# A change to a kernel

A Trainium2 kernel in raw Bass. Each change is traced through the code before it is run; then its result is given, and at the end why.

## The inputs

From the reference program:

~~~python
D_MODEL = 1024
BATCH = 1
SEQ = 2048
DEPTH = 1
HEAD_DIM = 64
ROPE_THETA = 10000.0
RMS_EPS = 1e-6
NEG_INF = -1e30
DIL_PAIRS = ((128, 1), (512, 4), (2048, 16))
DIL_HEADS = 4
DIL_TOTAL_HEADS = len(DIL_PAIRS) * DIL_HEADS
DIL_W = DIL_TOTAL_HEADS * HEAD_DIM
DIL_BLOCK = 64
SWA_Q_HEADS = 8
SWA_KV_HEADS = 2
SWA_WINDOW = 128
SWA_BLOCK = 128
SWA_QW = SWA_Q_HEADS * HEAD_DIM
SWA_KVW = SWA_KV_HEADS * HEAD_DIM
N_BRANCHES = 2
IN_SPLITS = tuple(int(v) for v in np.cumsum([DIL_W, DIL_W, DIL_W, SWA_QW, SWA_KVW, SWA_KVW, D_MODEL]))
IN_WIDTH = 3 * DIL_W + SWA_QW + 2 * SWA_KVW + N_BRANCHES * D_MODEL
MOE_GROUPS = 4
EXPERTS_PER_GROUP = 8
N_EXPERTS = MOE_GROUPS * EXPERTS_PER_GROUP
TOP_K = 2
D_EXPERT = 512
MOE_BLOCK = 128
N_MOD = 6
kernel_name = 'hybrid_dilated_swa_hmoe_adaln_encoder'
_drawn_inputs = setup_inputs
def setup_inputs(seed: int = 0) -> dict:
    key = jax.random.key(seed)
    ks = jax.random.split(key, 20)
    f32 = jnp.float32
    nrm = lambda k, shape, fan: jax.random.normal(k, shape, f32) * (fan ** -0.5)
    L, D = DEPTH, D_MODEL
    return {
        'x': jax.random.normal(ks[0], (BATCH, SEQ, D), f32),
        'c': jax.random.normal(ks[1], (BATCH, D), f32),
        'positions': jnp.broadcast_to(jnp.arange(SEQ, dtype=jnp.int32), (BATCH, SEQ)),
        'w_ada': nrm(ks[2], (L, D, N_MOD * D), D),
        'b_ada': 0.02 * jax.random.normal(ks[3], (L, N_MOD * D), f32),
        'g_mix': 1.0 + 0.05 * jax.random.normal(ks[4], (L, D), f32),
        'w_in': nrm(ks[5], (L, D, IN_WIDTH), D),
        'sink_logits': jax.random.normal(ks[6], (L, SWA_Q_HEADS), f32),
        'w_branch_a': nrm(ks[7], (L, DIL_HEADS * HEAD_DIM, D), DIL_HEADS * HEAD_DIM),
        'w_branch_b': nrm(ks[8], (L, SWA_QW, D), SWA_QW),
        'w_out': nrm(ks[9], (L, D, D), D),
        'g_ffn': 1.0 + 0.05 * jax.random.normal(ks[10], (L, D), f32),
        'w_group': nrm(ks[11], (L, D, MOE_GROUPS), D),
        'b_group': 0.01 * jax.random.normal(ks[12], (L, MOE_GROUPS), f32),
        'w_route': nrm(ks[13], (L, D, N_EXPERTS), D),
        'b_route': 0.01 * jax.random.normal(ks[14], (L, N_EXPERTS), f32),
        'w_expert_gate': nrm(ks[15], (L, N_EXPERTS, D, D_EXPERT), D),
        'w_expert_up': nrm(ks[16], (L, N_EXPERTS, D, D_EXPERT), D),
        'w_expert_down': nrm(ks[17], (L, N_EXPERTS, D_EXPERT, D), D_EXPERT),
        'g_final': 1.0 + 0.05 * jax.random.normal(ks[18], (D,), f32),
    }
def setup_inputs(seed=0):
    import zlib
    import numpy as np
    out = dict(_drawn_inputs(seed))
    spreads = {}
    factors = {'sink_logits': 8.0, 'b_group': 3.189, 'b_route': 3.824}
    for name, (base, spread) in spreads.items():
        noise = np.random.default_rng([zlib.crc32(name.encode()), seed]).standard_normal(out[name].shape)
        drawn = base * np.exp(spread * noise) if base else spread * noise
        out[name] = __import__('jax').numpy.asarray(drawn.astype(out[name].dtype))
    for name, factor in factors.items():
        out[name] = (out[name] * factor).astype(out[name].dtype)
    return out
~~~

## The kernel

This version passes the check below. Parts that the changes do not touch are left out, as marked.

~~~python
import numpy as np
import concourse.bass as bass
from concourse import mybir
from contextlib import ExitStack
F32 = mybir.dt.float32
F32R = mybir.dt.float32r
BF16 = mybir.dt.bfloat16
F16 = mybir.dt.float16
I32 = mybir.dt.int32
ALU = mybir.AluOpType
ACT = mybir.ActivationFunctionType
AX = mybir.AxisListType
ds = bass.ds
P = 128
SEQ = 2048
D = 1024
KD = D // P
TT = SEQ // P
HD = 64
# ... lines 20 to 23 left out
SCALE = HD ** -0.5
EPS = 1e-6
# ... lines 26 to 28 left out
E = 32
GROUPS = 4
PER_GROUP = E // GROUPS
DE = 512
KE = DE // P
BLK = 128
MAX_BLOCKS = SEQ * 2 // BLK + E
CHUNK = 512
PAD_ROWS = P
# ... lines 38 to 44 stand in the diff
EARLY, LATER = range(KD // 2), range(KD // 2, KD)
MOD_CHUNKS = N_MOD * D // CHUNK
MOD_HALVES = 2 * FIRST_MOD
WADA = 3
MOD_LOADS = (3, 3, 2, 0)
XBUF = 3
# ... lines 51 to 53 left out
OUT_LOADS = KD // 4
PASSES = 8
PASS_COLS = 384
TILES_PER_GROUP = 2 * TT
PIECE = PASS_COLS // 2
SWA_T0 = 3 * TILES_PER_GROUP
STEPS = 4 * TILES_PER_GROUP
# ... lines 61 to 63 left out
CHUNKS = SEQ // CHUNK
TILES = CHUNK // P
NJOBS = 6
def wait(eng, sem, n):
    if not (isinstance(n, int) and n <= 0):
        eng.wait_ge(sem, n)
class Chain:
    def __init__(self, eng, sem):
        self.eng, self.sem, self.n = eng, sem, 0
    def __call__(self, ins):
        ins.then_inc(self.sem, 1)
        self.n = self.n + 1
        return ins
    def join(self):
        wait(self.eng, self.sem, self.n)
def two_pi_parts():
    rest, parts = 2 * np.pi, []
    for bits in (8, 10, 24):
        scale = 2.0 ** (bits - 1 - np.floor(np.log2(rest)))
        parts.append(float(np.float32(np.floor(rest * scale) / scale)))
# ... lines 84 to 88 left out
def body(nc, A, out, ctx):
# ... lines 90 to 93 left out
    rows_d = dram("mod_rows", [N_MOD, D])
    mT_d = dram("mT_d", [P, KD, SEQ])
    x1_d = dram("x1_d", [SEQ, D])
    h2_d = dram("h2_d", [SEQ + PAD_ROWS // 2, D])
    y_d = dram("y_d", [2 * SEQ + PAD_ROWS, D])
    class Plan:
        def __init__(self, at):
            self.at = at
        def __call__(self, name, shape, dt=F32):
            size = int(np.prod(shape[1:])) * {F32: 4, F32R: 4, I32: 4, BF16: 2, F16: 2}[dt]
            t = nc.alloc_sbuf_tensor_at("sb_" + name, shape, dt, offset=self.at)
            self.at += (size + 31) // 32 * 32
            return t
# ... lines 107 to 196 left out
    tables = Plan(after_hT - KD * SEQ * 4)
    pair_w = tables("pair_w", [P, TT, 2])
# ... lines 199 to 210 left out
    m_in = [m5(f"m_in{c}", [P, KD, P]) for c in range(2)]
    m_hi = [m5(f"m_hi{c}", [P, KD, P], F32R) for c in range(2)]
    m_lo = [m5(f"m_lo{c}", [P, KD, P], F32R) for c in range(2)]
    x_in = [m5(f"x_in{c}", [P, D]) for c in range(2)]
    x1 = [m5(f"x1{c}", [P, D]) for c in range(2)]
    h2 = [m5(f"h2{c}", [P, D]) for c in range(2)]
    h2T = m5("h2T", [P, KD, P])
    sq2 = m5("sq2", [P, D])
    zero_rows = m5("zero_rows", [PAD_ROWS // 2, D])
    w_rt = m5("w_rt", [P, KD, GROUPS + E])
    st2 = m5("st2", [P, 8])
    assert m5.at <= nc.sbuf_usable_end
    m6 = Plan(tables.at + TT * (GROUPS + E) * 4)
# ... lines 224 to 265 left out
    m8 = Plan(tables.at)
    xg = m8("xg", [P, D])
    x_hiT = m8("x_hiT", [P, KD, P], F32R)
    x_loT = m8("x_loT", [P, KD, P], F32R)
    hg = m8("hg", [P, DE])
    h_hiT = m8("h_hiT", [P, KE, P], F32R)
    h_loT = m8("h_loT", [P, KE, P], F32R)
    y_sb = m8("y_sb", [P, D])
    gi = m8("gi", [P, 1], I32)
# ... lines 275 to 298 stand in the diff
    O_ps = ctx.enter_context(nc.psum_tensor("O_ps", [P, 512], F32))
    PS = [bank[0], bank[1], bank[2], S_ps[:, 0, :], S_ps[:, 1, :], E_ps[:, 0, :], E_ps[:, 1, :], O_ps]
    sems = {}
    def sem(name):
        if name not in sems:
            sems[name] = ctx.enter_context(nc.semaphore(name))
        return sems[name]
# ... lines 306 to 325 left out
    def units(g):
        return (0,) if g < 3 else (0, 1)
    def weight_row(n):
        return ((n // TT) % 2) * KD + (n % TT) // 2
    def gu_row(e, part, k):
        return ((e + 1) % 2 * 2 + part) * KD + k
# ... lines 332 to 337 stand in the diff
    def turn_bank(n):
        return PS[(0, 1, 3, 4, 5, 6, 7)[n % TURN_BANKS]][:]
    def late_piece(T):
        return T if isinstance(T, int) and 0 <= T < LATE else None
    def late_due(T, after):
        if isinstance(T, int) and T - after >= KD - 1 and (T - after) % KD == KD - 1 and (T - after) // KD < LATE_CHUNKS:
            return (T - after) // KD
        return None
    def schedule(eng, step):
# ... lines 347 to 349 left out
        def looped(g, first, last, loads):
            with eng.Fori(first // 2, last // 2) as i:
                for c in range(2):
                    step(2 * i + c, c, [g] * 5, loads)
        for g in range(4):
            T0 = g * TILES_PER_GROUP
            end = T0 + TILES_PER_GROUP - 2
# ... lines 357 to 360 left out
            elif g < 3:
                looped(g, T0 + 4, end, True)
            else:
                looped(g, T0 + 4, STEPS - TT - 2, True)
                straight(STEPS - TT - 2)
                straight(STEPS - TT - 1)
                looped(g, STEPS - TT, end, False)
            for T in range(end, T0 + TILES_PER_GROUP):
# ... lines 369 to 376 stand in the diff
    MERGE_STEP = {1: 0, 2: 1, 4: 2, 5: 3}
    JOB_STEP = 2
    def job_of(q, tile, rows):
        m = max(m for m, job in enumerate(JOBS) if any(t == tile and r == rows for t, r, _ in job))
        return NJOBS * q + m + 1
    def job_bank(q, m):
        return (2, 3, 6, 7, 2, 3)[m] if q == 0 else 4 * (m % 2) + 2
    @block.sync
    def _(sp):
# ... lines 386 to 388 left out
        def ada_half(n):
            j, h = n // 2, n % 2
            wait(sp, sem("mod_added"), (KD // 2) * (n - WADA + 1))
            sp.dma_start(wada[n % WADA][:], wv[:, h * (KD // 2):(h + 1) * (KD // 2), j * CHUNK:(j + 1) * CHUNK]).then_inc(sem(f"slot_in{n % WADA}"), 16)
        def x_in_round(q):
            wait(sp, sem("xT_done"), KD * (q - XBUF + 1))
            sp.dma_start(x_round[q % XBUF][:], xv[:, ROUND * q:ROUND * (q + 1), :]).then_inc(sem(f"x_in{q % 2}"), 16)
        def late_in(m):
            wait(sp, sem("late_added"), m - 1)
            j, k = FIRST_MOD + m // KD, m % KD
            sp.dma_start(late_w[m % 2][:].rearrange("p (a n) -> p a n", a=1), wv[:, k:k + 1, j * CHUNK:(j + 1) * CHUNK]).then_inc(sem(f"late_in{m % 2}"), 16)
        def late_offsets_in(i):
            wait(sp, sem("late_rows"), i)
            j = FIRST_MOD + i
            sp.dma_start(late_bias[:], A["b_ada"][0:1, j * CHUNK:(j + 1) * CHUNK]).then_inc(sem("g_in"), 16)
            if j // 2 == 4:
                sp.dma_start(late_gain[:], A["g_ffn"][0:1, (j % 2) * CHUNK:(j % 2 + 1) * CHUNK]).then_inc(sem("g_in"), 16)
# ... lines 406 to 409 left out
        def piece(n, c):
            if not isinstance(n, int) or n >= TT + 2:
                sp.wait_ge(sem("w_lo_ready"), n - 1)
            t = n % TT
            sp.dma_start(w_raw[c][:].rearrange("p (a b m) -> p a b m", a=1, b=1), wq[:, ds(n // TT, 1), ds(t // 2, 1), c * PIECE:(c + 1) * PIECE]).then_inc(sem(f"w_in{c}"), 16)
        sp.dma_start(c_col[:], A["c"].rearrange("a (k p) -> p (a k)", p=P), allow_slow_non_contiguous=True).then_inc(sem("c_in"), 16)
        sp.dma_start(bias_col[:], A["b_ada"][0:1, 0:2 * D].rearrange("a (j p) -> p (a j)", p=P), allow_slow_non_contiguous=True).then_inc(sem("g_in"), 16)
        sp.dma_start(gain_col[:], A["g_mix"][0:1, :].rearrange("a (j p) -> p (a j)", p=P), allow_slow_non_contiguous=True).then_inc(sem("g_in"), 16)
# ... lines 418 to 429 left out
        for h in range(2):
            rows = slice(h * (KD // 2), (h + 1) * (KD // 2))
            sp.dma_start(w_first[:, rows, :].rearrange("p (a k) m -> p a k m", a=1), wq[:, 0:1, rows, :]).then_inc(sem(f"w_in{h}"), 16)
# ... lines 433 to 437 left out
        def step(T, c, gs, loads):
# ... lines 439 to 445 left out
            if g is not None:
                S = T - 3
                s, t = (S // TT) % 2, tile_of(S)
                tok = first_token(g, t)
                for u in units(g):
# ... lines 451 to 459 left out
                    sp.dma_start(dst, src).then_inc(sem(f"o_out{1 - c}{u}"), 16)
# ... lines 461 to 463 left out
        for c in range(2):
            sp.wait_ge(sem(f"o_out{c}0"), 16 * STEPS // 2)
            sp.wait_ge(sem(f"o_out{c}1"), 16 * TILES_PER_GROUP // 2)
        gv = A["w_gb"]
        def gate_piece(tile, j, last_use):
            wait(sp, sem("g_lo_ready"), last_use)
            cols = slice(j * (GATE_COLS // 2), (j + 1) * (GATE_COLS // 2))
            sp.dma_start(g_raw[j][:], gv[ds(tile, 1), :, cols].rearrange("a p m -> (a p) m")).then_inc(sem(f"g_in{j}"), 16)
        odv = o_dil.rearrange("g (t p) m -> p t g m", p=P)
        obv = o_swa.rearrange("(t p) m -> p t m", p=P)
        def merge_in(j):
# ... lines 475 to 477 left out
            sp.dma_start(od[j % 2][:], odv[:, j]).then_inc(sem(f"od_in{j % 2}"), 16)
            sp.dma_start(ob[j % 2][:], obv[:, j]).then_inc(sem(f"od_in{j % 2}"), 16)
# ... lines 480 to 496 left out
        sp.wait_ge(sem("merged"), CHUNKS * KD)
        sp.wait_ge(sem("g_lo_ready"), 2 * CHUNKS * KD)
        def tile_in(t, c):
            sp.dma_start(m_in[c][:], mT_d[:, :, ds(t * P, P)]).then_inc(sem(f"m_in{c}"), 16)
            sp.dma_start(x_in[c][:], xv[:, ds(t, 1), :].rearrange("p a n -> p (a n)")).then_inc(sem(f"x_in{c}"), 16)
        for k in range(KD):
            wait(sp, sem("wo_lo_ready"), k - 3)
            sp.dma_start(wo_raw[k % 4][:], wov[:, k, :]).then_inc(sem(f"slot_in{k % 4}"), 16)
            if k == 0:
                for c in range(2):
                    sp.wait_ge(sem(f"mT_out{c}"), 16 * (CHUNKS * KD // 2 + 1))
                tile_in(0, 0)
            if k == 3:
                sp.wait_ge(sem("rows_out"), 16 * LATE_CHUNKS)
                for n, (t, row) in enumerate(((gt1b, 2), (A2b, 4), (B2b, 3))):
                    sp.dma_start(t[:], rows_d[row:row + 1, :].broadcast_to([P, D])).then_inc(sem("rows_in"), 16)
                sp.dma_start(w_rt[:], A["w_rt"].rearrange("(k p) n -> p k n", p=P)).then_inc(sem("rows_in"), 16)
                sp.wait_ge(sem("zero_rows"), 1)
                sp.dma_start(h2_d[SEQ:SEQ + PAD_ROWS // 2, :], zero_rows[:]).then_inc(sem("pads_out"), 16)
        def tile_out(t, c):
            sp.wait_ge(sem("h2_ready"), t + 1)
            sp.dma_start(x1_d[ds(t * P, P), :], x1[c][:]).then_inc(sem(f"x1_out{c}"), 16)
            sp.dma_start(h2_d[ds(t * P, P), :], h2[c][:]).then_inc(sem(f"x1_out{c}"), 16)
        tile_in(1, 1)
        with sp.Fori(0, TT // 2 - 1) as i:
# ... lines 522 to 532 left out
        sp.sem_inc(sem("h2_stored"), 1)
        sp.wait_ge(sem("logits_ready"), TT)
        sp.dma_start(r_bias[:], A["b_rt"][0:1, :].broadcast_to([P, GROUPS + E])).then_inc(sem("rows_in"), 16)
        wgu_v = A["w_gate_up"].rearrange("e (k p) n -> p e k n", p=P)
        wd_v = A["w_expert_down"].rearrange("a e (k p) n -> p (a e) k n", p=P)
        def gu_piece(e, k, slot):
            sp.dma_start(w_in[slot][:].rearrange("p (a n) -> p a n", a=1), wgu_v[:, ds(e, 1), k, :]).then_inc(sem(f"ring_in{slot}"), 16)
        def dn_piece(e, k, slot):
            sp.dma_start(w_in[slot][:].rearrange("p (a n) -> p a n", a=1), wd_v[:, ds(e, 1), k, :]).then_inc(sem(f"ring_in{slot}"), 16)
        for k in range(KD):
            slot = (k + 2 * RING - KD) % RING
            if k >= RING:
                sp.wait_ge(sem("gu_lo_ready"), k - RING + 1)
            gu_piece(0, k, slot)
        def expert_in(e):
            for j in range(PIECES):
                if j >= RING:
                    sp.wait_ge(sem("gu_lo_ready"), KD * (e + 1) + j - RING + 1)
                elif isinstance(e, int) and e == 0:
                    sp.wait_ge(sem("gu_lo_ready"), KD - RING + j + 1)
                elif j < RING - KE:
                    sp.wait_ge(sem("gu_lo_ready"), KD * e + RING + j + 1)
                else:
                    sp.wait_ge(sem("dn_lo_ready"), KE * e - RING + j + 1)
                if j < KD:
                    gu_piece(e + 1, j, j % RING)
                else:
                    dn_piece(e, j - KD, j % RING)
        expert_in(0)
        with sp.Fori(1, E - 1) as e:
            expert_in(e)
# ... lines 564 to 606 stand in the diff
        ch(nc.gpsimd.memset(ident[:], 0.0))
        ch(nc.gpsimd.memset(ones_col, 1.0))
        ch(nc.gpsimd.memset(eps_col, EPS))
        ch(nc.gpsimd.memset(half_pi, float(np.pi / 2)))
        ch.join()
        nc.gpsimd.affine_select(out=ident[:], in_=ident[:], compare_op=ALU.not_equal, fill=1.0, base=0,
# ... lines 613 to 646 left out
        def scale_rows(q):
            pool.wait_ge(sem("rstd"), q + 1)
            for r in POOL_ROWS[q]:
                row = x_round[q % XBUF][:, r, :]
                nc.gpsimd.tensor_scalar(row, row, rstd1[:, ROUND * q + r:ROUND * q + r + 1], None, ALU.mult).then_inc(sem("xn_pool"), 1)
# ... lines 652 to 655 left out
        for q in range(1, ROUNDS):
            scale_rows(q)
        pool.wait_ge(sem("sumsq"), TT)
# ... lines 659 to 674 left out
        def step(T, c, gs, loads):
            if gs[0] is not None:
                lower_tile(T + 1, 1 - c, gs[0])
            if loads and not (isinstance(T, int) and T + TT >= PASSES * TT):
# ... lines 679 to 685 left out
        with pool.Fori(0, CHUNKS * KD // 2) as i:
            for c in range(2):
                lower_gate(2 * i + c, c)
        def lower_tile_out(t, c):
            pool.wait_ge(sem("m_hi_ready"), t + 1)
            nc.gpsimd.tensor_tensor(m_lo[c][:], m_in[c][:], m_hi[c][:].bitcast(F32), ALU.subtract).then_inc(sem("m_lo_ready"), 1)
# ... lines 692 to 695 left out
        with pool.Fori(1, TT // 2) as i:
# ... lines 697 to 714 left out
        def gather_block(g):
            nc.gpsimd.tensor_copy(gi[:], gather_idx[:, ds(g, 1)]).then_inc(sem("gi_ready"), 1)
            pool.wait_ge(sem("gi_ready"), g + 1)
            pool.sem_inc(sem("row_dmas"), 1)
            nc.gpsimd.indirect_dma_start(xg[:], None, h2_d, bass.IndirectOffsetOnAxis(ap=gi[:, 0:1], axis=0)).then_inc(sem("xg_in"), 16)
        def scatter_block(g):
# ... lines 721 to 723 left out
            pool.sem_inc(sem("row_dmas"), 1)
            nc.gpsimd.indirect_dma_start(y_d, bass.IndirectOffsetOnAxis(ap=si[:, 0:1], axis=0), y_sb[:], None).then_inc(sem("y_out"), 16)
        pool.sem_inc(sem("y_free"), 1)
# ... lines 727 to 731 left out
        with pool.Fori(1, total) as g:
            pool.wait_ge(sem("xgT_done"), g + 2)
            gather_block(g + 2)
            scatter_block(g - 1)
            pool.wait_ge(sem("y_out"), 16 * g)
            pool.sem_inc(sem("y_free"), 1)
        scatter_block(total - 1)
# ... lines 739 to 744 stand in the diff
        nc.scalar.activation(c_sil[:], c_col[:], ACT.Silu).then_inc(sem("c_silu"), 1)
        def raise_tile(T, c, g):
            tok = first_token(g, tile_of(T))
            nc.scalar.activation(h_hi[c][:], hT[:, :, ds(tok, P, step=dilation(g))], ACT.Copy).then_inc(sem("h_hi_ready"), 1)
        def raise_piece(T, c):
            act.wait_ge(sem(f"w_in{c}"), 16 * (T // 2 + 2))
# ... lines 751 to 753 left out
            nc.scalar.activation(w_hi[:, ds(k, 1), c * PIECE:(c + 1) * PIECE], raw, ACT.Copy).then_inc(sem("w_hi_ready"), 1)
        def squares(q):
            act.wait_ge(sem(f"x_in{q % 2}"), 16 * (q // 2 + 1))
            for r in range(ROUND):
                t = ROUND * q + r
                wait(act, sem("sumsq"), t)
                nc.scalar.activation(sq1[:], x_round[q % XBUF][:, r, :], ACT.Square, accum_out=ssq1[:, t:t + 1]).then_inc(sem("sumsq"), 1)
            act.wait_ge(sem("sumsq"), ROUND * (q + 1))
            at = slice(ROUND * q, ROUND * (q + 1))
            nc.scalar.activation(rms1[:, at], ssq1[:, at], ACT.Sqrt, bias=eps_col, scale=1.0 / D).then_inc(sem("rms"), 1)
        def scale_rows(q):
            act.wait_ge(sem("rstd"), q + 1)
            for r in range(ROUND):
                if r not in POOL_ROWS[q]:
                    row = x_round[q % XBUF][:, r, :]
                    nc.scalar.activation(row, row, ACT.Copy, scale=rstd1[:, ROUND * q + r:ROUND * q + r + 1]).then_inc(sem("xn_act"), 1)
        def take_blocks(q):
            act.wait_ge(sem("columns"), 1)
            for k in range(1, KD, 2):
                act.wait_ge(sem("xT_done"), KD * q + k + 1)
                nc.scalar.activation(hT[:, k, q * CHUNK:(q + 1) * CHUNK], turn_bank(KD * q + k), ACT.Identity, bias=B1[:, k:k + 1], scale=A1[:, k:k + 1]).then_inc(sem("h_all_act"), 1)
        def raise_first(i):
            act.wait_ge(sem(f"w_in{i // 2}"), 16)
            rows = slice(2 * i, 2 * i + 2)
            nc.scalar.activation(w_hi[:, rows, :], w_first[:, rows, :], ACT.Copy).then_inc(sem("w_hi_ready"), 4)
# ... lines 779 to 787 left out
        nc.scalar.activation(cos_t[:], turn[:], ACT.Sin, bias=half_pi, scale=-1.0).then_inc(sem("angles_ready"), 1)
# ... lines 789 to 802 left out
        def take_projection(T, c, g):
            act.wait_ge(sem("proj_done"), T + 1)
            wait(act, sem("rot_done"), T)
# ... lines 806 to 815 left out
        def step(T, c, gs, loads):
# ... lines 817 to 821 left out
            def probs_T(u):
# ... lines 823 to 828 left out
                nc.scalar.activation(eT[:, :, 0:w], src, ACT.Copy).then_inc(sem("eT_ready"), 1)
            def exponentials(u):
# ... lines 831 to 833 left out
                row = o_row[c][u]
                for h in range(2):
                    last = nc.scalar.activation(e_sb[u][:, h, 0:w], e_sb[u][:, h, 0:w], ACT.Exp, bias=row[:, h, HD:HD + 1],
                                                scale=SCALE, accum_out=row[:, h, HD + 1:HD + 2])
# ... lines 838 to 894 left out
        for q in range(CHUNKS):
            more = q + 1 < CHUNKS
            for n in range(KD):
# ... lines 898 to 913 left out
                act.dma_start(mT_d[:, n:n + 1, q * CHUNK:(q + 1) * CHUNK], mg[c][:].rearrange("p (a s) -> p a s", a=1)).then_inc(sem(f"mT_out{c}"), 16)
        def high_out(k):
            act.wait_ge(sem(f"slot_in{k % 4}"), 16 * (MOD_LOADS[k % 4] + k // 4 + 1))
            nc.scalar.activation(wo_hi[:, k, :], wo_raw[k % 4][:], ACT.Copy).then_inc(sem("wo_hi_ready"), 1)
        high_out(0)
        def high_tile(t, c, i):
            act.wait_ge(sem(f"m_in{c}"), 16 * (i + 1))
            wait(act, sem("y_done"), t - 1)
            nc.scalar.activation(m_hi[c][:], m_in[c][:], ACT.Copy).then_inc(sem("m_hi_ready"), 1)
        def norm_tile(t, c):
            act.wait_ge(sem("x1_ready"), t + 1)
            nc.scalar.activation(sq2[:], x1[c][:], ACT.Square, accum_out=st2[:, 0:1]).then_inc(sem("sumsq"), 1)
            act.wait_ge(sem("meansq"), t + 1)
            nc.scalar.activation(st2[:, 2:3], st2[:, 1:2], ACT.Sqrt).then_inc(sem("rms"), 1)
# ... lines 928 to 947 left out
        with act.Fori(1, TT // 2 - 1) as i:
# ... lines 949 to 954 left out
        def gate_up_high(e, k, slot, count):
            act.wait_ge(sem(f"ring_in{slot}"), count)
            nc.scalar.activation(gu[:, ds(gu_row(e, 0, k), 1), :], w_in[slot][:].rearrange("p (a n) -> p a n", a=1), ACT.Copy).then_inc(sem("gu_hi_ready"), 1)
        def next_expert_high(g, e, pieces):
            wait(act, sem("gu_done"), g)
            for j in pieces:
                gate_up_high(e + 1, j, j % RING, ring_count(e, j))
        def down_high(g, e, extra=0):
            wait(act, sem("down_done"), g)
            for k in range(KE):
                slot = (KD + k) % RING
                act.wait_ge(sem(f"ring_in{slot}"), ring_count(e, KD + k) - extra)
                nc.scalar.activation(dn_hi[:, k, :], w_in[slot][:], ACT.Copy).then_inc(sem("dn_hi_ready"), 1)
        def rows_T(g):
            act.wait_ge(sem("xgT_done"), g + 1)
            if not isinstance(g, int) or g > 0:
                act.wait_ge(sem("gu_done"), g)
            for j in range(2):
                last = nc.scalar.activation(x_hiT[:, 4 * j:4 * j + 4, :], PS[2 + j][:].rearrange("p (k s) -> p k s", k=4), ACT.Copy)
            last.then_inc(sem("xT_high"), 1)
        def rows_out(g):
            act.wait_ge(sem("down_done"), g + 1)
            act.wait_ge(sem("y_free"), g + 1)
            for j in range(2):
                last = nc.scalar.activation(y_sb[:, j * 512:(j + 1) * 512], PS[4 + j][:], ACT.Copy)
            last.then_inc(sem("y_ready"), 1)
        def block_head(g):
            act.wait_ge(sem("gu_done"), g + 1)
            wait(act, sem("hT_done"), g)
            nc.scalar.activation(hg[:], PS[0][:], ACT.Silu).then_inc(sem("silu_done"), 1)
            rows_T(g + 1)
        def block_tail(g):
            if not isinstance(g, int):
                rows_out(g - 1)
            act.wait_ge(sem("hT_done"), g + 1)
            nc.scalar.activation(h_hiT[:], PS[6][:].rearrange("p (k s) -> p k s", k=KE), ACT.Copy).then_inc(sem("hT_high"), 1)
        for k in range(KD):
            slot = (k + 2 * RING - KD) % RING
            gate_up_high(0, k, slot, 16 * (k // RING + 1))
        act.sem_inc(sem("y_ready"), 1)
# ... lines 995 to 1001 left out
        with act.Fori(1, total) as g:
            e = act.value_load(expert_of[0:1, ds(g, 1)], min_val=0, max_val=E - 1)
            e_was = act.value_load(expert_of[0:1, ds(g - 1, 1)], min_val=0, max_val=E - 1)
            with act.If(e_was < e):
                with act.If(e < E - 1):
                    next_expert_high(g, e, EARLY)
                    block_head(g)
                    next_expert_high(g, e, LATER)
# ... lines 1010 to 1015 stand in the diff
            with act.Else():
# ... lines 1017 to 1051 stand in the diff
        link = lambda ins: (ch(ins), ch.join())
        def add_chunk(j):
            for k in range(KD):
                n, m = 2 * j + k // (KD // 2), KD * j + k
                if k % (KD // 2) == 0:
                    dve.wait_ge(sem(f"slot_in{n % WADA}"), 16 * (n // WADA + 1))
                wait(dve, sem("mod_added"), m)
                acc, w, by = mod_sum[j % 2][:], wada[n % WADA][:, k % (KD // 2), :], c_sil[:, k:k + 1]
                if k == 0:
                    wait(dve, sem("mod_mm"), j - 1)
                    ins = nc.vector.tensor_scalar(acc, w, by, None, ALU.mult)
                else:
                    ins = nc.vector.scalar_tensor_tensor(acc, w, by, acc, ALU.mult, ALU.add)
                ins.then_inc(sem("mod_added"), 1)
        def take_columns():
            dve.wait_ge(sem("mod_mm"), FIRST_MOD)
            dve.wait_ge(sem("g_in"), 32)
# ... lines 1069 to 1071 left out
            dve.sem_inc(sem("columns"), 1)
        def row_stats(q):
            dve.wait_ge(sem("rms"), q + 1)
            at = slice(ROUND * q, ROUND * (q + 1))
            nc.vector.reciprocal(rstd1[:, at], rms1[:, at]).then_inc(sem("rstd"), 1)
# ... lines 1077 to 1090 left out
        dve.sem_inc(sem("turned"), 1)
# ... lines 1092 to 1107 left out
        def rotary(S, g):
            row = tile_of(S) + (0 if g == 3 else TT * g)
            nh = 4 if g < 3 else 5
            dve.wait_ge(sem("proj_evicted"), S + 1)
            wait(dve, sem("qkT_done"), S)
            cos_b = cos_t[:, ds(row, 1), :].broadcast_to([P, 2 * nh, HALF])
            sin_b = sin_t[:, ds(row, 1), :].broadcast_to([P, nh, HALF])
# ... lines 1115 to 1122 left out
        def late_add(m):
            i, k = m // KD, m % KD
            dve.wait_ge(sem(f"late_in{m % 2}"), 16 * (m // 2 + 1))
            wait(dve, sem("late_added"), m)
            acc, w, by = late_sum[i % 2][:], late_w[m % 2][:], c_sil[:, k:k + 1]
            if k == 0:
                wait(dve, sem("late_mm"), i - 1)
                ins = nc.vector.tensor_scalar(acc, w, by, None, ALU.mult)
            else:
                ins = nc.vector.scalar_tensor_tensor(acc, w, by, acc, ALU.mult, ALU.add)
            ins.then_inc(sem("late_added"), 1)
        def late_take(i):
            j = FIRST_MOD + i
            dve.wait_ge(sem("late_mm"), i + 1)
            dve.wait_ge(sem("g_in"), 32 + 16 * (i + 1) + 16 * min(max(j - 7, 0), 2))
            wait(dve, sem("rows_out"), 16 * i)
            ins = nc.vector.tensor_tensor(late_row[:], PS[4][0:1, :], late_bias[:], ALU.add)
            if j // 2 == 4:
                link(ins)
                ins = nc.vector.scalar_tensor_tensor(late_row[:], late_row[:], 1.0, late_gain[:], ALU.add, ALU.mult)
            ins.then_inc(sem("late_rows"), 1)
        def step(T, c, gs, loads):
            g1, g2, g3 = gs[2], gs[3], gs[4]
            if g1 is not None:
                S = T - 1
# ... lines 1148 to 1166 left out
            for u in (0, 1):
                if g2 is not None and u in units(g2):
                    S = T - 2
# ... lines 1170 to 1195 left out
                if g3 is not None and u in units(g3):
                    S = T - 3
                    n = unit(g3, S, u)
                    row = o_row[1 - c][u]
# ... lines 1200 to 1214 left out
        def lower_chunk(q, k, cc):
            dve.wait_ge(sem("x_hi_ready"), KD * q + k + 1)
            at = (slice(None), ds(k, 1), ds(q * CHUNK, CHUNK))
# ... lines 1218 to 1243 left out
        def lower_rows(q):
            for b in range(3):
                dve.wait_ge(sem("o_hi_ready"), 3 * q + b + 1)
                at = (slice(None), slice(2 * b, 2 * b + 2), slice(None))
# ... lines 1248 to 1254 left out
        for q in range(CHUNKS):
            more = q + 1 < CHUNKS
# ... lines 1257 to 1273 left out
        dve.wait_ge(sem("rows_in"), 64)
# ... lines 1275 to 1283 left out
            dve.wait_ge(sem("sumsq"), 1 * TT + t + 1)
            nc.vector.tensor_scalar(st2[:, 1:2], st2[:, 0:1], 1.0 / D, EPS, ALU.mult, ALU.add).then_inc(sem("meansq"), 1)
            dve.wait_ge(sem("rms"), ROUNDS + t + 1)
            nc.vector.reciprocal(st2[:, 3:4], st2[:, 2:3]).then_inc(sem("rstd"), 1)
            dve.wait_ge(sem("rstd"), ROUNDS + t + 1)
# ... lines 1289 to 1302 left out
        dve.wait_ge(sem("rows_in"), 80)
# ... lines 1304 to 1363 left out
        def wide_rows(row, n):
            return row[:].rearrange("p (a n) -> p a n", a=1).broadcast_to([P, TT, n])
# ... lines 1366 to 1378 left out
        dve.sem_inc(sem("tables_ready"), 1)
        def gate_up_low(e, k, slot, count):
            dve.wait_ge(sem("gu_hi_ready"), count)
            raw = w_in[slot][:].rearrange("p (a n) -> p a n", a=1)
            nc.vector.tensor_tensor(gu[:, ds(gu_row(e, 1, k), 1), :], raw, gu[:, ds(gu_row(e, 0, k), 1), :].bitcast(F32), ALU.subtract).then_inc(sem("gu_lo_ready"), 1)
        def next_expert_low(e, pieces):
            for j in pieces:
                gate_up_low(e + 1, j, j % RING, KD * (e + 1) + j + 1)
        def down_low(e):
            for k in range(KE):
                dve.wait_ge(sem("dn_hi_ready"), KE * e + k + 1)
                nc.vector.tensor_tensor(dn_lo[:, k, :], w_in[(KD + k) % RING][:], dn_hi[:, k, :].bitcast(F32), ALU.subtract).then_inc(sem("dn_lo_ready"), 1)
# ... lines 1391 to 1402 left out
        for k in range(KD):
            gate_up_low(0, k, (k + 2 * RING - KD) % RING, k + 1)
# ... lines 1405 to 1411 left out
        with dve.Fori(1, total) as g:
# ... lines 1413 to 1418 left out
                    next_expert_low(e, LATER)
                with dve.Else():
                    block_head(g)
                block_tail(g)
                down_low(e)
            with dve.Else():
# ... lines 1425 to 1474 stand in the diff
        pe.wait_ge(sem("c_silu"), 1)
        def mod_columns(j):
            pe.wait_ge(sem("mod_added"), KD * (j + 1))
            for c in range(CHUNK // P):
                last = nc.tensor.matmul(bank[2][:, 4 * j + c:4 * j + c + 1], mod_sum[j % 2][:, c * P:(c + 1) * P], ones_col, start=True, stop=True)
            last.then_inc(sem("mod_mm"), 1)
# ... lines 1481 to 1495 left out
        for q in range(1, ROUNDS):
# ... lines 1497 to 1499 left out
        def project(T, c, g, ks):
            row = ((T // TT) % 2) * KD
            for k in ks:
                for a, (x, w) in enumerate(((h_hi, w_hi), (h_hi, w_lo), (h_lo, w_hi))):
                    last = nc.tensor.matmul(bank[c][:, 0:PASS_COLS].rearrange("p (a m) -> p a m", a=1), x[c][:, k, :], w[:, ds(row + k, 1), :], start=(k == 0 and a == 0), stop=(k == KD - 1 and a == 2))
            if ks[-1] == KD - 1:
                last.then_inc(sem("proj_done"), 1)
        def step(T, c, gs, loads):
            g, g1, g2, g3 = gs[1], gs[2], gs[3], gs[4]
            if g is not None:
                pe.wait_ge(sem("h_lo_ready"), T + 1)
                pe.wait_ge(sem("w_lo_ready"), TT * (T // TT) + TT)
                wait(pe, sem("proj_evicted"), T - 1)
                project(T, c, g, (0, 1, 2, 3))
            if late_due(T, 2) is not None:
                i = late_due(T, 2)
                pe.wait_ge(sem("late_added"), KD * (i + 1))
                wait(pe, sem("late_rows"), i)
# ... lines 1518 to 1531 left out
            two = (g2 == 3 or g3 == 3)
            for u in (0, 1):
# ... lines 1534 to 1541 left out
                if g2 is not None and u in units(g2):
                    S = T - 2
# ... lines 1544 to 1548 left out
                    wait(pe, sem("masked"), n)
# ... lines 1550 to 1561 left out
                if g3 is not None and u in units(g3):
                    S = T - 3
                    n = unit(g3, S, u)
                    pe.wait_ge(sem("eT_ready"), n + 1)
                    wait(pe, sem("o_done"), n)
# ... lines 1567 to 1575 left out
        pe.sem_inc(sem("gates_done"), 2)
# ... lines 1577 to 1658 left out
        pe.wait_ge(sem("rows_in"), 64)
# ... lines 1660 to 1702 left out
            last.then_inc(sem("gu_done"), 1)
# ... lines 1704 to 1770 left out
~~~

## The check

Each version is built for the chip and then run in the instruction-level simulator with its race detector on. The run must end, and the outputs must be finite and agree with the reference within bounds. A version can fail by a data race, a semaphore race, a deadlock, NaN or inf, wrong values, a read of memory that it has not written, or a refusal by the build. The simulator fills memory that was never written with NaN and refuses most reads of bytes that still belong to an earlier tile.

## Change 1, to the kernel above

~~~diff
--- before.py
+++ after.py
@@ -38,7 +38,8 @@
 ROUND = 4
 ROUNDS = SEQ // P // ROUND
 FIRST_MOD = 4
-LAG = ROUND + 1
+PAIRS = TT // 2
+W_LOADS = 1 + 7 * 16 // 2
 RING = 6
 PIECES = KD + KE
 assert PIECES == 2 * RING
@@ -275,24 +276,29 @@
     si = m8("si", [P, 1], I32)
     dn_hi = m8("dn_hi", [P, KE, D], F32R)
     dn_lo = m8("dn_lo", [P, KE, D], F32R)
+    gu_at = m8.at
     gu = m8("gu", [P, 4 * KD, 2 * DE], F32R)
     assert m8.at - 2 * KD * 2 * DE * 4 >= m6.at
     ring_at = m8.at
     w_in = [m8(f"w_in{s}", [P, 2 * DE]) for s in range(RING)]
     assert m8.at <= nc.sbuf_usable_end, (m8.at, nc.sbuf_usable_end)
-    m9 = Plan(tables.at)
-    yp = [m9(f"yp{r}", [P, 2, D]) for r in range(ROUND)]
-    acc = m9("acc", [P, 2 * ROUND, D])
-    sq3 = m9("sq3", [P, D])
-    ssq3 = m9("ssq3", [P, ROUND])
-    ms3 = m9("ms3", [P, ROUND])
-    rms3 = m9("rms3", [P, ROUND])
-    rstd3 = m9("rstd3", [P, ROUND])
-    assert m9.at <= ring_at
+    assert E % 2 == 0 and 2 * KD == TT and 2 * DE == D
+    xl = Plan(gu_at + TT * D * 4)("xl", [P, TT, D])
     early = Plan(ring_at)
     gt2b = early("gt2b", [P, D])
     gfb = early("gfb", [P, D])
-    xl = [early(f"xl{r}", [P, D]) for r in range(ROUND)]
+    m9 = Plan(tables.at)
+    front = (6, 8, 2)
+    yp = [m9(f"yp{t}", [P, 2, D]) for t in range(front[0])]
+    sq3 = m9("sq3", [P, D])
+    ssq3 = m9("ssq3", [P, TT])
+    ms3 = m9("ms3", [P, TT])
+    rms3 = m9("rms3", [P, TT])
+    rstd3 = m9("rstd3", [P, TT])
+    assert m9.at <= gu_at
+    for place, n in ((Plan(gu_at), front[1]), (early, front[2])):
+        yp += [place(f"yp{len(yp) + i}", [P, 2, D]) for i in range(n)]
+    assert len(yp) == TT and early.at <= nc.sbuf_usable_end
     bank = [ctx.enter_context(nc.psum_tensor(f"bank{i}", [P, 512], F32)) for i in range(3)]
     S_ps = ctx.enter_context(nc.psum_tensor("S_ps", [P, 2, 512], F32))
     E_ps = ctx.enter_context(nc.psum_tensor("E_ps", [P, 2, 512], F32))
@@ -332,6 +338,15 @@
     def ring_count(e, j):
         first = 2 if j % RING >= 2 * RING - KD else 1
         return 16 * (first + 2 * e + j // RING + 1)
+    ring_loads = lambda slot: ring_count(E - 2, slot + RING) // 16 + (slot >= 2)
+    Y_IN = [(f"ring_in{s}", 16 * (ring_loads(s) + 1)) for s in range(RING)]
+    Y_IN += [(f"x_in{c}", 16 * (ROUNDS // 2 + TT // 2 + 1)) for c in range(2)]
+    Y_IN += [(f"od_in{c}", 16 * (TT + 1)) for c in range(2)]
+    Y_IN += [(f"mT_out{c}", 16 * (CHUNKS * KD // 2 + 2)) for c in range(2)]
+    Y_IN += [(f"w_in{c}", 16 * (W_LOADS + 1)) for c in range(2)]
+    Y_IN += [(f"o_out{c}1", 16 * (TILES_PER_GROUP // 2 + 1)) for c in range(2)]
+    X1_IN = [(f"m_in{c}", 16 * (TT // 2 + 1)) for c in range(2)] + [(f"g_in{c}", 16 * (CHUNKS * KD + 1)) for c in range(2)]
+    assert len(Y_IN) == TT
     def group_of(T):
         return min(max(T, 0) // TILES_PER_GROUP, 3)
     TURN_BANKS = 7
@@ -369,8 +384,6 @@
                 straight(T)
         for T in range(STEPS, STEPS + 3):
             straight(T)
-    def acc_row(t):
-        return acc[:, ds(t % (2 * ROUND), 1), :].rearrange("p a n -> p (a n)")
     JOBS = ([(0, "b", k) for k in range(4)], [(u, "a", k) for k in range(2) for u in range(2)], [(1, "b", k) for k in range(4)],
             [(2, "b", k) for k in range(4)], [(u, "a", k) for k in range(2) for u in (2, 3)], [(3, "b", k) for k in range(4)])
     assert len(JOBS) == NJOBS
@@ -564,43 +577,22 @@
         for k in range(KE):
             sp.wait_ge(sem("dn_lo_ready"), KE * (E - 2) + k + 1)
             dn_piece(E - 1, k, (KD + k) % RING)
+        sp.wait_ge(sem("half_free"), 1)
+        x1v = x1_d.rearrange("(t p) n -> p t n", p=P)
+        for r in range(4):
+            sp.dma_start(xl[:, 4 * r:4 * r + 4, :], x1v[:, 4 * r:4 * r + 4]).then_inc(sem(X1_IN[r][0]), 16)
         sp.wait_ge(sem("dn_lo_ready"), KE * E)
         for t, row in ((gt2b, rows_d[5:6, :]), (gfb, A["g_final"].rearrange("(a n) -> a n", a=1))):
             sp.dma_start(t[:], row.broadcast_to([P, D])).then_inc(sem("rows_in"), 16)
         yv = y_d[0:2 * SEQ, :].rearrange("(t p two) n -> p t two n", p=P, two=2)
-        x1v = x1_d.rearrange("(t p) n -> p t n", p=P)
         ov = out.rearrange("a (t p) n -> p (a t) n", p=P)
-        def x1_in(t, r):
-            sp.dma_start(xl[r][:], x1v[:, ds(t, 1)].rearrange("p a n -> p (a n)")).then_inc(sem(f"slot_in{r}"), 16)
-        def outputs_in(t, r):
-            sp.dma_start(yp[r][:], yv[:, ds(t, 1)].rearrange("p a two n -> p (a two) n")).then_inc(sem(f"slot_in{r}"), 16)
-        def last_out(t, r):
+        sp.wait_ge(sem("experts_done"), 1)
+        for t in range(TT):
+            sp.dma_start(yp[t][:], yv[:, t]).then_inc(sem(Y_IN[t][0]), 16)
+        for t in range(TT):
             sp.wait_ge(sem("out_ready"), t + 1)
-            sp.dma_start(ov[:, ds(t, 1), :].rearrange("p a n -> p (a n)"), acc_row(t)).then_inc(sem(f"out_stored{r}"), 16)
-        for r in range(ROUND):
-            sp.sem_inc(sem(f"out_stored{r}"), 16)
-            x1_in(r, r)
-        sp.wait_ge(sem("experts_done"), 1)
-        for r in range(ROUND):
-            outputs_in(r, r)
-        def last_round(q, more):
-            for r in range(ROUND):
-                t = ROUND * q + r
-                if more:
-                    sp.wait_ge(sem("acc_ready"), t + 1)
-                    outputs_in(t + ROUND, r)
-                    x1_in(t + ROUND, r)
-                if not isinstance(t, int) or t >= LAG:
-                    last_out(t - LAG, (r - LAG) % ROUND)
-        last_round(0, True)
-        last_round(1, True)
-        with sp.Fori(2, TT // ROUND - 1) as q:
-            last_round(q, True)
-        last_round(TT // ROUND - 1, False)
-        for t in range(TT - LAG, TT):
-            last_out(t, t % ROUND)
-        for r in range(ROUND):
-            sp.wait_ge(sem(f"out_stored{r}"), 16 * (TT // ROUND + 1))
+            sp.dma_start(ov[:, t, :], yp[t][:, 0, :]).then_inc(sem("out_stored"), 16)
+        sp.wait_ge(sem("out_stored"), 16 * TT)
     @block.gpsimd
     def _(pool):
         ch = Chain(pool, sem("pool_chain"))
@@ -739,6 +731,10 @@
         pool.wait_ge(sem("y_out"), 16 * total)
         pool.wait_ge(sem("xg_in"), 16 * (total + 2))
         pool.sem_inc(sem("experts_done"), 1)
+        pool.wait_ge(sem("rows_in"), 112)
+        for t in range(TT):
+            pool.wait_ge(sem("mixed"), t + 1)
+            nc.gpsimd.tensor_tensor(yp[t][:, 0, :], yp[t][:, 0, :], gt2b[:], ALU.mult).then_inc(sem("gated_rows"), 1)
     @block.scalar
     def _(act):
         act.wait_ge(sem("c_in"), 16)
@@ -1010,6 +1006,8 @@
                     block_tail(g)
                     down_high(g, e)
                 with act.Else():
+                    act.wait_ge(sem("gu_done"), g)
+                    act.sem_inc(sem("half_free"), 1)
                     block_head(g)
                     block_tail(g)
                     down_high(g, e, 16)
@@ -1017,35 +1015,23 @@
                 block_head(g)
                 block_tail(g)
         rows_out(total - 1)
-        def weigh(q, r):
-            t = ROUND * q + r
-            act.wait_ge(sem(f"slot_in{r}"), 16 * (MOD_LOADS[r] + OUT_LOADS) + 32 * (q + 1))
-            wait(act, sem(f"out_stored{r}"), 16 * q)
-            act.sem_inc(sem("last_waits"), 1)
-            w0 = pair_w[:, ds(t, 1), 0:1].rearrange("p a b -> p (a b)")
-            nc.scalar.activation(acc_row(t), yp[r][:, 0, :], ACT.Copy, scale=w0).then_inc(sem("first_weighed"), 1)
-        def roots(q):
-            act.wait_ge(sem("meansq"), TT + q + 1)
-            nc.scalar.activation(rms3[:], ms3[:], ACT.Sqrt).then_inc(sem("rms"), 1)
-        def last_round(q, more):
-            for r in range(ROUND):
-                if r < ROUND - 1:
-                    weigh(q, r + 1)
-                elif more:
-                    weigh(q + 1, 0)
-                if r == 0 and not (isinstance(q, int) and q == 0):
-                    roots(q - 1)
-                t = ROUND * q + r
-                wait(act, sem("sumsq"), 2 * TT + t)
-                act.wait_ge(sem("acc_ready"), t + 1)
-                act.sem_inc(sem("last_waits"), 1)
-                nc.scalar.activation(sq3[:], acc_row(t), ACT.Square, accum_out=ssq3[:, r:r + 1]).then_inc(sem("sumsq"), 1)
-        weigh(0, 0)
-        last_round(0, True)
-        with act.Fori(1, TT // ROUND - 1) as q:
-            last_round(q, True)
-        last_round(TT // ROUND - 1, False)
-        roots(TT // ROUND - 1)
+        def weigh(t):
+            act.wait_ge(sem(Y_IN[t][0]), Y_IN[t][1])
+            nc.scalar.activation(yp[t][:, 0, :], yp[t][:, 0, :], ACT.Copy, scale=pair_w[:, t, 0:1]).then_inc(sem("first_weighed"), 1)
+        def squares_of(t):
+            act.wait_ge(sem("acc_ready"), t + 1)
+            wait(act, sem("sumsq"), 2 * TT + t)
+            nc.scalar.activation(sq3[:], yp[t][:, 0, :], ACT.Square, accum_out=ssq3[:, t:t + 1]).then_inc(sem("sumsq"), 1)
+        def roots(r):
+            act.wait_ge(sem("meansq"), TT + r + 1)
+            nc.scalar.activation(rms3[:, 2 * r:2 * r + 2], ms3[:, 2 * r:2 * r + 2], ACT.Sqrt).then_inc(sem("rms"), 1)
+        for t in range(TT + 4):
+            if t < TT:
+                weigh(t)
+            if 0 <= t - 3 < TT:
+                squares_of(t - 3)
+            if t >= 4 and t % 2 == 1:
+                roots((t - 5) // 2)
     @block.vector
     def _(dve):
         ch = Chain(dve, sem("dve_chain"))
@@ -1425,50 +1411,34 @@
                 block_head(g)
                 block_tail(g)
         dve.wait_ge(sem("rows_in"), 112)
-        def total_row(q, r):
-            t = ROUND * q + r
-            steps_done = [0]
-            def link3(ins):
-                steps_done[0] += 1
-                ins.then_inc(sem("last_step"), 1)
-                dve.wait_ge(sem("last_step"), 2 * t + steps_done[0])
-            w1 = pair_w[:, ds(t, 1), 1:2].rearrange("p a b -> p (a b)")
-            row = acc_row(t)
+        def mix(t):
             dve.wait_ge(sem("first_weighed"), t + 1)
-            link3(nc.vector.scalar_tensor_tensor(row, yp[r][:, 1, :], w1, row, ALU.mult, ALU.add))
-            link3(nc.vector.tensor_tensor(row, row, gt2b[:], ALU.mult))
-            nc.vector.tensor_tensor(row, row, xl[r][:], ALU.add).then_inc(sem("acc_ready"), 1)
-        def means(q):
-            dve.wait_ge(sem("sumsq"), 2 * TT + ROUND * (q + 1))
-            nc.vector.tensor_scalar(ms3[:], ssq3[:], 1.0 / D, EPS, ALU.mult, ALU.add).then_inc(sem("meansq"), 1)
-        def inverse_roots(q):
-            dve.wait_ge(sem("rms"), ROUNDS + TT + q + 1)
-            nc.vector.reciprocal(rstd3[:], rms3[:]).then_inc(sem("rstd"), 1)
-            dve.wait_ge(sem("rstd"), ROUNDS + TT + q + 1)
-        def finish(t, r):
-            nc.vector.scalar_tensor_tensor(acc_row(t), acc_row(t), rstd3[:, r:r + 1], gfb[:], ALU.mult, ALU.mult).then_inc(sem("out_ready"), 1)
-        def last_round(q):
-            for r in range(ROUND):
-                t = ROUND * q + r
-                total_row(q, r)
-                if not isinstance(q, int) or t >= ROUND:
-                    if r == 0:
-                        if not isinstance(q, int) or q > 1:
-                            finish(t - LAG, ROUND - 1)
-                        means(q - 1)
-                    else:
-                        if r == 1:
-                            inverse_roots(q - 1)
-                        finish(t - LAG, r - 1)
-        last_round(0)
-        last_round(1)
-        with dve.Fori(2, TT // ROUND) as q:
-            last_round(q)
-        finish(TT - LAG, ROUND - 1)
-        means(TT // ROUND - 1)
-        inverse_roots(TT // ROUND - 1)
-        for r in range(ROUND):
-            finish(TT - ROUND + r, r)
+            nc.vector.scalar_tensor_tensor(yp[t][:, 0, :], yp[t][:, 1, :], pair_w[:, t, 1:2], yp[t][:, 0, :], ALU.mult, ALU.add).then_inc(sem("mixed"), 1)
+        def add_residual(t):
+            dve.wait_ge(sem(X1_IN[t // 4][0]), X1_IN[t // 4][1])
+            dve.wait_ge(sem("gated_rows"), t + 1)
+            nc.vector.tensor_tensor(yp[t][:, 0, :], yp[t][:, 0, :], xl[:, t, :], ALU.add).then_inc(sem("acc_ready"), 1)
+        def means(r):
+            dve.wait_ge(sem("sumsq"), 2 * TT + 2 * r + 2)
+            nc.vector.tensor_scalar(ms3[:, 2 * r:2 * r + 2], ssq3[:, 2 * r:2 * r + 2], 1.0 / D, EPS, ALU.mult, ALU.add).then_inc(sem("meansq"), 1)
+        def finish(r):
+            dve.wait_ge(sem("rms"), ROUNDS + TT + r + 1)
+            nc.vector.reciprocal(rstd3[:, 2 * r:2 * r + 2], rms3[:, 2 * r:2 * r + 2]).then_inc(sem("rstd"), 1)
+            dve.wait_ge(sem("rstd"), ROUNDS + TT + r + 1)
+            for t in (2 * r, 2 * r + 1):
+                nc.vector.scalar_tensor_tensor(yp[t][:, 0, :], yp[t][:, 0, :], rstd3[:, t:t + 1], gfb[:], ALU.mult, ALU.mult).then_inc(sem("out_ready"), 1)
+        for t in range(TT + 2):
+            if t < TT:
+                mix(t)
+            if t >= 2:
+                add_residual(t - 2)
+            if t >= 5 and t % 2 == 1:
+                means((t - 5) // 2)
+            if t >= 6 and t % 2 == 0:
+                finish((t - 6) // 2)
+        means(PAIRS - 1)
+        finish(PAIRS - 2)
+        finish(PAIRS - 1)
     @block.tensor
     def _(pe):
         pe.wait_ge(sem("ident_ready"), 1)
~~~

### Trace

1. The hunks, in order.
   - Constants: `LAG` goes; `PAIRS` = 8 and `W_LOADS` = 57 come.
   - SBUF: `xl` becomes one [P,16,D] tensor at `gu_at + 65536`. `yp` becomes 16 tensors over three places, `acc` goes, and the statistics widen to 16 columns.
   - `ring_loads`, `Y_IN` and `X1_IN` reuse old DMA semaphores with computed targets. `acc_row` goes.
   - SP: waits on `half_free`, four `xl` loads, 16 `yp` loads, 16 stores on one `out_stored`.
   - Pool: 16 multiplies by `gt2b`.
   - ACT: `half_free` in the last-expert branch, then `weigh`, `squares_of` and `roots`, unrolled.
   - DVE: `mix`, `add_residual`, `means` and `finish`, unrolled.

2. Space, from `tables.at`.
   - m8 up to `gu_at`: 3·4096 + 3·2048 + 4096 + 2·32 + 2·16384 = 55360. m9: 6·8192 + 4096 + 4·64 = 53504, so the assert holds with 1856 bytes to spare.
   - `yp6..13` take 65536 bytes from `gu_at` and end exactly where `xl` starts. `xl` ends at `gu_at + 131072` = `ring_at`.
   - `early`: 4096·2 + 2·8192 = 24576, exactly the six ring slots. Names run yp6..yp13, then yp14 and yp15, because `len(yp)` is read before each extension.
   - No live buffers of the tail overlap.

3. Is the upper half of `gu` free when `xl` lands?
   - `gu_row(31,…)` gives rows 0..15 and `gu_row(30,…)` gives rows 16..31. `xl` starts at row 16 (16·4096 = 65536).
   - ACT runs `act.wait_ge(sem("gu_done"), g)` at the first block g of expert 31, then `half_free` rises. All earlier blocks have finished their gate and up matmuls.
   - This is the same condition under which `next_expert_high` would overwrite those rows with expert e+1. That branch is not taken for e = 31, so nobody writes them again. ACT's and DVE's own writes there precede the matmuls that read them. Closed.

4. Can the `half_free` wait hang?
   - SP has already issued all four `dn_piece(E - 1, …)`, so ACT's `down_high(g, e, 16)` can be fed. `gu_done` ≥ g was already required by `block_head(g - 1)`.
   - The branch needs a change to e = 31. SP's unconditional wait for `dn_lo_ready` at KE*E already needs every expert to be visited. The increment happens once.
   - `x1_d` was written under `x1_out{c}`, the semaphore shared with the `h2` stores. The waits ahead of `h2_stored` are left out. The gathers of `h2_d` depend on the same point.

5. Do the reused semaphores have the claimed totals?
   - ring: the initial eight pieces use slots 4,5,0,1,2,3,4,5. Experts 0..30 add 62 per slot, and the last four down pieces use slots 2,3,4,5. Totals are 63,63,64,64,65,65. The formula gives first + 62 (63 for slots 0..3, 64 for slots 4 and 5) plus one for slot ≥ 2: the same.
   - `x_in{c}`: two rounds and eight tiles, target 11·16. `squares` waits for 16 at q = 0, so each round is one load.
   - `od_in{c}`: two DMAs for each of eight tiles, 16, target 17·16.
   - `mT_out{c}`: SP's old final wait is 17·16, target 18·16.
   - `w_in{c}`: one first load plus 56 pieces. `raise_piece` at T = 111 waits for 16·57, target 58·16.
   - `o_out{c}1`: 16 stores, old final wait 16·16, target 17·16.
   - `m_in{c}`: eight loads, target 9·16. `g_in{c}`: the wait for 64 on `g_lo_ready` fits 32 tiles with two halves, so 32 loads each, target 33·16.
   - Earlier waits on all of these lie at or below the old totals, and SP issues each new DMA only after the old ones have been waited for, so a new increment cannot stand in for an old one. Each new DMA is alone in flight on its semaphore. Some of the older issuing lines are left out, but the printed waits fit.

6. `mT_out{c}` was raised by DMAs from ACT and is now raised by one from SP. The older increments were awaited by SP in `sp.wait_ge(sem(f"mT_out{c}"), …)`, so they are ordered first. The Trainium skill does not say that a semaphore belongs to one issuing queue; in its DMA page a completion adds up to 16, and the full count means that the data landed.

7. When SP loads `yp`, who still uses the bytes?
   - `experts_done` follows `y_out` at 16·total, hence the last scatter, `y_ready`, and `down_done` of the last block. The PE runs matmuls in program order, so the last expert's gate/up and down reads of `gu`, `dn_hi` and `dn_lo` are finished.
   - ACT's `rows_T(total)` into `x_hiT` precedes `rows_out(total - 1)` on the same FIFO engine. Gathers are closed by `xg_in` at 16·(total + 2).
   - yp14 and yp15, `gt2b` and `gfb` lie on ring slots, whose last readers are covered by `dn_lo_ready` at 128. SP waits for that first.
   - `sq3` lies on the tail of `dn_lo`. ACT writes it only after `weigh(0)` saw a post-`experts_done` load. Closed.

8. Data path for tile t.
   - DMA, then ACT scales half 0 and raises `first_weighed`. DVE `mix` reads half 1, whose landing it inherits from ACT's wait, and raises `mixed`. Pool multiplies and raises `gated_rows`, then DVE adds `xl` and raises `acc_ready`.
   - Pool waits for `rows_in` 112: 64 + 16 + 32, right. Pool's operands are F32 in SBUF with no PSUM, which is legal.
   - The DVE read-after-write between `mix` and `add_residual` passes through Pool's semaphore. The VectorE page warns that the drain alone is not a fence, and here a real wait stands.

9. Does `finish` race with the square or the residual?
   - `means(r)` waits for `sumsq` 32 + 2r + 2, so ACT has read both rows, and ACT had waited for `acc_ready`. `finish(r)` runs later on DVE and waits for `rms` 4 + 16 + r + 1, then for its own `rstd`.
   - Prior counts: `meansq` 16, `rms` and `rstd` 20, `sumsq` 32. `sq3` reuse is held by `wait(act, sem("sumsq"), 2 * TT + t)`. Statistics columns are separate.

10. Deadlock in the tail?
   - First trips: ACT t = 3 does `weigh(3)` and `squares_of(0)`, which needs `add_residual(0)` at DVE t = 2. ACT t = 5 needs `means(0)` at DVE t = 5. That needs `weigh(5)`, issued before it, and squares 0 and 1, done by ACT t = 4. DVE t = 6 then needs `roots(0)`.
   - Middle, t = 11: `roots(3)` waits for `means(3)`, which waits for squares up to 7, done at ACT t = 10.
   - Last: DVE t = 17 does `add_residual(15)` and `means(6)`. ACT t = 18 squares 15. `means(7)` waits for `sumsq` 48, `roots(7)` runs at ACT t = 19, and `finish(6)` and `finish(7)` follow. All eight pairs are covered and no cycle exists.

11. Output: SP waits for `out_ready` t+1, which rises in tile order, and stores `yp[t][:, 0, :]`, untouched afterwards. The shared `out_stored` is awaited only at its full 256, so mixed completions cannot mislead. The arithmetic remains (y0·w0 + y1·w1)·gt2 + x1, normalised and times g_final.

12. Weighing: no fault was found. The riskiest access is the early `xl` load over expert 30's weights. It is closed by `act.wait_ge(sem("gu_done"), g)` ahead of `half_free`. The remaining doubt is in left-out lines that might add loads to a reused semaphore. The forecast is a pass.

Verdict before the run: it passes the check (chance of passing: 88 in 100).

### Result

The version passed the check.

## Why change 1 passed

A near version deadlocked:

~~~text
DeadlockException: Deadlock detected!
simulate(): machine quiescent with 18 timeline(s) still parked — deadlock:
  core 0 I-1484: parked on SemWait { wait: SyncWait { sync_type: semaphore, id: 158, ant_name: Some("out_ready"), wait_mode: sem_ge_imm, wait_value: Some(1), wait_reg: None }, receive_overhead_ns: 0 }
  core 0 I-17776: parked on SemWait { wait: SyncWait { sync_type: semaphore, id: 97, ant_name: Some("barrier_Pool_Activation_PE_DVE_SP_release"), wait_mode: sem_ge_imm, wait_value: Some(1), wait_reg: None }, receive_overhead_ns: 12 }
[cut]
~~~

From that version to this one:

~~~diff
--- before.py
+++ after.py
@@ -1024,5 +1024,5 @@
             nc.scalar.activation(sq3[:], yp[t][:, 0, :], ACT.Square, accum_out=ssq3[:, t:t + 1]).then_inc(sem("sumsq"), 1)
         def roots(r):
-            act.wait_ge(sem("meansq"), ROUNDS + TT + r + 1)
+            act.wait_ge(sem("meansq"), TT + r + 1)
             nc.scalar.activation(rms3[:, 2 * r:2 * r + 2], ms3[:, 2 * r:2 * r + 2], ACT.Sqrt).then_inc(sem("rms"), 1)
         for t in range(TT + 4):
~~~

The tail reuses counting semaphores that earlier phases have already raised, and each has its own base. `meansq` was raised only by the `TT` = 16 norm tiles. The first phase goes straight from `ssq1` to `Sqrt` with a bias, so it adds `ROUNDS` = 4 to `rms` and `rstd` but nothing to `meansq`. `roots(r)` must therefore wait for `TT + r + 1`, and `finish(r)` for `ROUNDS + TT + r + 1`.

The near version put `ROUNDS` into the `meansq` wait as well. `roots(0)` then needed 21, which only `means(4)` supplies, and `means(4)` needs `sumsq` 42, that is, ten squares. ACT stops at its trip t = 5 with squares 0 to 2 and `weigh` 0 to 5 issued. DVE reaches `means(0)`, which makes `meansq` 17, and then `mix(6)` waits for `first_weighed` 7, which ACT cannot give.

No `finish` runs, so SP stays parked on `out_ready` at 1, the wait the message names. That ACT and DVE stand at these points is derived from the code, since the message is cut. The rule comes from the code: a wait's target is the semaphore's earlier total plus the increments that the waiter needs, and these must not depend on anything that its own engine issues only after the wait.

On a chip. No chip run of this version is shown, and a pass in the simulator leaves that open.

The trace in hindsight. The forecast was right. Step 9 decided it with "Prior counts: `meansq` 16, `rms` and `rstd` 20, `sumsq` 32", and step 10 with the interleaving of ACT and DVE. Parts of step 5 rested on left-out loading lines. Steps 4 and 6 also leaned on left-out lines, for the `x1_d` stores and the seventeenth count of `mT_out{c}`. Step 7 did not treat the DVE write of `x_loT` for the block past the last, whose bytes `yp1` covers; its order is in left-out lines. The pass settles these doubts for the simulator only.

To carry over. When a rewritten tail keeps using counting semaphores from earlier phases, recount each base separately, because phases may raise `rms` without raising `meansq`; then check that the engine waiting can still issue what its target needs.
